# A change to a kernel

A Trainium2 kernel in raw Bass. Each change is traced through the code before it is run; then its result is given, and at the end why.

## The inputs

From the reference program:

~~~python
D_MODEL = 1024
BATCH = 1
SEQ = 512
DEPTH = 2
GRID_W = 64
CTX_LEN = 256
N_MIXERS = 2
N_ATTN_LAYERS = (DEPTH + N_MIXERS - 1) // N_MIXERS
N_RET_LAYERS = DEPTH // N_MIXERS
HEAD_DIM = 64
N_HEADS = D_MODEL // HEAD_DIM
N_KV_HEADS = N_HEADS // 4
GQA_GROUP = N_HEADS // N_KV_HEADS
WINDOW = 128
ATTN_BLOCK = 128
ATTN_PROJ = (N_HEADS + 2 * N_KV_HEADS) * HEAD_DIM
RET_HEADS = D_MODEL // 256
RET_QK_DIM = D_MODEL // RET_HEADS
RET_V_DIM = 2 * D_MODEL // RET_HEADS
RET_VWIDTH = 2 * D_MODEL
RET_CHUNK = 128
RET_PROJ = 2 * D_MODEL + 2 * RET_VWIDTH
D_FF = -(-8 * D_MODEL // (3 * 256)) * 256
ROPE_BASE = 10000.0
EPS = 1e-6
NEG_INF = -1e30
HY_WIDTH = D_MODEL // 4
HY_GROUPS = 4
ATT_WIDTH = D_MODEL // 2
ATT_HEADS = 4
ATT_HEAD_DIM = ATT_WIDTH // (2 * ATT_HEADS)
POOL_WINDOWS = (2, 4, 8, 16)
POOL_WIDTH = D_MODEL - HY_WIDTH - ATT_WIDTH
POOL_GROUP = POOL_WIDTH // len(POOL_WINDOWS)
IN_WIDTH = 3 * HY_WIDTH + 3 * ATT_WIDTH + POOL_WIDTH
ROPE_THETA = 500000.0
def setup_inputs(seed=0):
    out = dict(first_inputs(seed))
    for name, value in second_inputs(seed + 1).items():
        if name != "x":
            out[name + "_2"] = value
    return out
def setup_inputs(seed=0):
    import zlib
    import numpy as np
    out = dict(_drawn_inputs(seed))
    spreads = {}
    factors = {'norm1_g': 4.291,
     'norm2_g': 4.164,
     'attn_q_norm': 8.0,
     'attn_k_norm': 8.0,
     'attn_sink': 8.0,
     'ret_gn_g': 6.874,
     'hy_conv_b_2': 3.981,
     'hy_fb1_2': 5.807,
     'hy_freq1_2': 5.002,
     'hy_fb2_2': 4.341,
     'hy_freq2_2': 5.056,
     'att_lq1_2': 8.0,
     'att_lk1_2': 4.78,
     'att_lk2_2': 9.41,
     'att_subln_g_2': 3.531,
     'pool_b_2': 7.455,
     'pool_scale_2': 3.926,
     'moe_bgc_2': 5.582,
     'moe_bgf_2': 28.236,
     'ple_bg_2': 27.55,
     'att_lq2_2': 3.278}
    for name, (base, spread) in spreads.items():
        noise = np.random.default_rng([zlib.crc32(name.encode()), seed]).standard_normal(out[name].shape)
        drawn = base * np.exp(spread * noise) if base else spread * noise
        out[name] = jnp.asarray(drawn.astype(out[name].dtype))
    for name, factor in factors.items():
        out[name] = (out[name] * factor).astype(out[name].dtype)
    return out
~~~

## The kernel

This version passes the check below. Parts that the changes do not touch are left out, as marked.

~~~python
import itertools
import math
from contextlib import ExitStack
import numpy as np
import concourse.bass as bass
from concourse import mybir
from concourse.alu_op_type import AluOpType as ALU
F32 = mybir.dt.float32
F32R = mybir.dt.float32r
ACT = mybir.ActivationFunctionType
AX = mybir.AxisListType
P = 128
D = 1024
S = 512
L = 256
# ... lines 16 to 28 left out
ALPHA = (2 * 2) ** 0.25
# ... lines 30 to 33 left out
NR = 18432
# ... lines 35 to 48 left out
def _plan():
    plan = [("att", 20), ("ff0", 66), ("ret", 64), ("ff1", 66)]
    for i in range(2):
        plan += [(f"win{i}", 14), (f"wqa{i}", 4), (f"wqk{i}", 0, 1), ("dft", 0, 1), (f"wqk{i}", 1, 2), ("dft", 1, 4),
                 ("idft", 4), (f"wout{i}", 8), (f"ple{i}", 10)]
    return [(name, i) for name, *n in plan for i in range(*n)]
UNITS = _plan()
# ... lines 56 to 64 left out
    def then_inc(self, sem, by):
        return self
NOTHING = Nothing()
class Engine:
    def __init__(self, e):
        self.e, self.met, self.at = e, {}, ()
    def wait_ge(self, sem, value):
        if self.met.get(sem.name, 0) < value:
            self.met[sem.name] = value
            if self.e is not None:
                self.e.wait_ge(sem, value)
    def matmul(self, o, w, x, first, last):
        return NOTHING if self.e is None else self.e.matmul(o, w, x, start=first, stop=last)
# ... lines 78 to 80 left out
        return NOTHING if self.e is None else self.e.matmul(o, x, ident, start=first, stop=False, is_transpose=True)
# ... lines 82 to 85 left out
    def tensor_tensor(self, *a):
        return NOTHING if self.e is None else self.e.tensor_tensor(*a)
    def tensor_scalar(self, *a):
        return NOTHING if self.e is None else self.e.tensor_scalar(*a)
    def scalar_tensor_tensor(self, *a):
        return NOTHING if self.e is None else self.e.scalar_tensor_tensor(*a)
# ... lines 92 to 95 left out
    def reduce_max(self, o, x):
        return NOTHING if self.e is None else self.e.reduce_max(o, x, AX.X)
    def reduce_sum(self, o, x):
        return NOTHING if self.e is None else self.e.reduce_sum(o, x, AX.X)
    def memset(self, o, v):
        return NOTHING if self.e is None else self.e.memset(o, v)
# ... lines 102 to 106 left out
        return NOTHING if self.e is None else self.e.dma_start(o, i, cond=used)
# ... lines 108 to 115 left out
    def wait_count(self, sem, value):
        if self.e is not None:
            self.e.wait_ge(sem, value)
    def value_load(self, x, low, high):
        return 0 if self.e is None else self.e.value_load(x, min_val=low, max_val=high)
class Signal:
# ... lines 122 to 125 left out
    def done(self, *events, by=1):
        self.n += by
        for event in events:
            self.table[event] = self.n
        return self.sem, by
    def mark(self, event):
        self.table[event] = self.n
    def at(self, event):
        return self.sem, self.value(event)
    def value(self, event):
        return self.table[event] if self.sure else self.table.get(event, 0)
    def now(self):
        return self.sem, self.n
class Ring:
    def __init__(self, aps):
        self.aps, self.n, self.place, self.back, self.before = aps, 0, {}, {}, ()
# ... lines 142 to 147 left out
    def of(self, name):
        return self.aps[self.place.get(name, 0) % len(self.aps)]
# ... lines 150 to 152 left out
    def give(self, name, *counts):
        self.back[self.place.get(name, -1)] = counts
    def behind(self, name, q):
        return self.back.get(self.place[name] + 1 + q - len(self.aps), ())
def build(nc, io, out):
    ctx = ExitStack()
    with ctx:
# ... lines 160 to 171 left out
        RT = sb("RT", [P, NR], F32R)
        RTX = nc.alloc_sbuf_tensor_at("RTX", [P, NR], F32, offset=rt_at)
        RTF = RT[:, :].bitcast(F32)
# ... lines 175 to 193 left out
        VL = sb("VL", [P, 3072], F32R)
        HD = nc.dram_tensor("placed_in", (NQ * P, D), F32, kind="Internal").ap()
        OD = nc.dram_tensor("placed_out", (NQ * P, D), F32, kind="Internal").ap()
        PS = ctx.enter_context(nc.psum_tensor("PS", [P, 8, 512], F32))
        PSF = PS[:, :, :].rearrange("p a b -> p (a b)")
        XS = [XF[:, 0:4096].rearrange("p (k t) -> p k t", k=8), XF[:, 4096:6144].rearrange("p (k t) -> p k t", k=8)]
        class Pair:
            def __init__(self, at, tiles, n):
                def view(t, a):
                    return t[:, a:a + tiles * n].rearrange("p (k t) -> p k t", k=tiles)
                self.hi, self.lo = view(RT, at), view(RT, at + tiles * n)
                self.hf, self.lf = view(RTF, at), view(RTF, at + tiles * n)
            def pair(self, k, c=0, n=None):
                n = self.hi.shape[2] if n is None else n
                return self.hi[:, k, c:c + n], self.lo[:, k, c:c + n]
        HS = [Pair(0, 8, S), Pair(8192, 8, L)]
        XP = [(0, 0, S), (1, S, L)]
        XO = XP[:1]
        pe_done, act_done, dve_done, pool_done = (signal("s_" + n) for n in ("pe", "act", "dve", "pool"))
        prm_in, x_in, zero_out, placed, result_out = (signal(n) for n in ("l_prm", "l_x", "l_zero", "l_sc", "l_out"))
        const_in = {n: signal("l_" + n) for n in ("c_a", "c_f", "c_m", "pt0", "pt1")}
        xb_in, ob_out = ([signal(f"{n}{z}") for z in range(2)] for n in ("l_xb", "l_ob"))
        got_in = [signal(f"l_g{z}") for z in range(8)]
        ada_in = [signal(f"l_a{z}") for z in range(12)]
        unit_in = [[signal(f"l_q{n}{z}") for z in range(2)] for n in range(NQ)]
        in_free, out_free, first_in = signal("s_in"), signal("s_out"), signal("l_first")
        bank = ring([PS[:, i, :] for i in range(8)])
        small = [0]
        def sm(n):
            a = small[0]
            small[0] += n
            assert small[0] <= 488
            return SM[:, a:a + n]
        def scr(i, n=512):
            return SCR[:, i, 0:n]
        def pc(name, a=0, n=1):
            c = PCOLS[name][0] + a
            return PRM[:, c:c + n]
        EPS6, EPS5, ONE = sm(1), sm(1), sm(1)
        class Weights:
            def __init__(self):
                n = len(UNITS)
# ... lines 236 to 242 stand in the diff
                for u, (name, i) in enumerate(UNITS):
                    r = turn[0] % 2
                    turn[0] += 1
                    self.raw.append(r)
                    self.raw_before.append(held.get(("r", r)))
                    held[("r", r)] = u
                    p = None
                    if not self.plain[u]:
                        if name.startswith("win") and i == 13:
# ... lines 252 to 257 stand in the diff
                    self.part.append(p)
                    self.part_before.append(held.get(("p", p)))
                    if p is not None:
                        held[("p", p)] = u
                    if name.startswith("wout"):
                        held[("p", 3)] = u
                    if name.startswith("ple"):
# ... lines 265 to 270 stand in the diff
                self.high = 0
                self.next_low = 0
# ... lines 273 to 278 stand in the diff
                return pool_done.at(("lo", u))
        W = Weights()
        def load_unit(sp, u):
            name, i = UNITS[u]
            r, b = W.raw[u], W.raw_before[u]
            if b is not None:
                sp.wait_ge(*(pe_done.at(("unit", b)) if W.plain[b] else W.lo_done(b)))
            if (name, i) in (("win1", 0), ("win1", 1)):
                for g in range(6):
                    sp.wait_ge(*got_in[g].at(("g", 0, g // 2)))
            sp.dma_start(W.raw_aps[r], io[name][i]).then_inc(*W.raw_in[r].done(("raw", u), by=16))
        def hi_upto(act, event, last=len(UNITS)):
            while W.high < len(UNITS):
                u = W.high
                if u > last or W.left_at(u) > pe_done.value(event):
                    return
                W.high += 1
                if W.plain[u]:
                    continue
                hi = W.parts[W.part[u]][0]
                if W.part_before[u] is not None:
                    act.wait_ge(*pe_done.at(("unit", W.part_before[u])))
                act.wait_ge(*W.raw_in[W.raw[u]].at(("raw", u)))
                act.activation(hi, W.raw_aps[W.raw[u]], ACT.Copy).then_inc(*act_done.done(("hi", u)))
        def lo_upto(pool, event, last=len(UNITS)):
            while W.next_low < len(UNITS):
                u = W.next_low
                if W.plain[u]:
                    W.next_low += 1
                    continue
                if u > last or W.left_at(u) > pe_done.value(event):
                    return
                W.next_low += 1
                hi, lo = W.parts[W.part[u]]
                pool.wait_ge(*act_done.at(("hi", u)))
                pool.tensor_tensor(lo, W.raw_aps[W.raw[u]], hi.bitcast(F32), ALU.subtract).then_inc(*pool_done.done(("lo", u)))
        def next_unit(pe):
            W.u += 1
            u = W.u
            if W.plain[u]:
                pe.wait_ge(*W.raw_in[W.raw[u]].at(("raw", u)))
                return W.raw_aps[W.raw[u]]
            pe.wait_ge(*act_done.at(("hi", u)))
            pe.wait_ge(*W.lo_done(u))
            return W.parts[W.part[u]]
        def next_block(pe):
            if W.b == UB:
                W.unit, W.b = next_unit(pe), 0
            w = [x[:, W.b * P:(W.b + 1) * P] for x in W.unit]
            W.b += 1
            return w
        def left():
            return [("unit", W.u)] if W.b == UB else []
        def act_constants(act, name, place, at, event):
            src = io[name]
            act.dma_start(BF[:, at:at + src.shape[1]], src).then_inc(*const_in[place].done(event, by=16))
        def take_bank(pe, name, n=512):
            o = bank.take(name)[:, 0:n]
# ... lines 337 to 343 stand in the diff
                for j, _, n in parts:
                    if ready is not None:
                        for count in ready(k, j):
# ... lines 347 to 354 stand in the diff
                    m = pe.matmul(o, w[1], hi, False, k == kt - 1)
                    if events:
                        m.then_inc(*pe_done.done(*events))
        def pe_project_pair(pe, keys, parts, ready):
            outs = [[take_bank(pe, key + (j,), n) for j, _, n in parts] for key in keys]
            assert W.b == UB
            us = []
            for i, k in itertools.product(range(len(parts)), range(8)):
                j = parts[i][0]
                for z, key in enumerate(keys):
                    if i == k == 0:
                        us.append((next_unit(pe), W.u))
                    unit, u = us[z]
                    if z == 0:
                        for count in ready(k, j):
                            pe.wait_ge(*count)
                    events = [key + (j,), *([("unit", u)] if i == len(parts) - 1 else [])] if k == 7 else []
                    three(pe, outs[z][i], [x[:, k * P:(k + 1) * P] for x in unit], h_pair(k, j), k == 0, k == 7, events)
        def pe_outputs(pe, key, kt, parts, x, ready, order=None):
            order = order or range(kt)
            outs = [[take_bank(pe, key + (m, j), n) for j, _, n in parts] for m in range(2)]
            for k, m in itertools.product(range(kt), range(2)):
                w = next_block(pe)
                for j, _, n in parts:
                    for count in ready(order[k], j):
                        pe.wait_ge(*count)
                xs = [x(order[k], j) for j, _, n in parts]
                for o, (hi, lo) in zip(outs[m], xs):
                    pe.matmul(o, w[0], hi, k == 0, False)
                    pe.matmul(o, w[0], lo, False, False)
                for i, (o, (hi, lo)) in enumerate(zip(outs[m], xs)):
                    events = [key + (m, parts[i][0])] if k == kt - 1 else []
                    events += left() if i == len(parts) - 1 else []
                    t = pe.matmul(o, w[1], hi, False, k == kt - 1)
                    if events:
                        t.then_inc(*pe_done.done(*events))
            for m in range(2, 8):
                pe_project(pe, key + (m,), kt, parts, lambda k, j: x(order[k], j))
# ... lines 393 to 398 left out
        def h_pair(k, j):
            return HS[j].pair(k)
        def h_ready(s):
            return lambda k, j: [act_done.at(("hi", s, k, j)), (pool_done if k % 2 else dve_done).at(("lo", s, k, j))]
        def pe_tokens(pe, key, tl, us):
            j, c = (0, tl * P) if tl < 4 else (1, (tl - 4) * P)
            o = take_bank(pe, key)
            for k in range(8):
                w = [x.rearrange("p (k c) -> p k c", k=4)[:, k % 4, :] for x in us[k // 4]]
                three(pe, o[:, 0:256], HS[j].pair(k, c, P), w, k == 0, k == 7, [key] if k == 7 else ())
# ... lines 409 to 483 left out
        def dve_norm_lo(dve, s, k, j, n, B):
# ... lines 485 to 487 left out
            dve.scalar_tensor_tensor(HS[j].lo[:, k, :], h, B[:, k:k + 1], HS[j].hf[:, k, :], ALU.add, ALU.subtract).then_inc(
                *dve_done.done(("lo", s, k, j)))
            h_ring.give(("h", s, k, j), dve_done.now())
        def act_norm(act, s, k, j, n, B):
            h = h_ring.of(("h", s, k, j))[:, 0:n]
            act.wait_ge(*dve_done.at(("h", s, k, j)))
            act.activation(HS[j].hi[:, k, :], h, ACT.Identity, bias=B[:, k:k + 1]).then_inc(*act_done.done(("hi", s, k, j)))
# ... lines 495 to 497 left out
        def pool_norm(pool, s, k, j, n):
# ... lines 499 to 502 left out
            pool.tensor_tensor(HS[j].lo[:, k, :], h, HS[j].hf[:, k, :], ALU.subtract).then_inc(
                *pool_done.done(("lo", s, k, j)))
# ... lines 505 to 571 left out
        def sp_ada(sp, a, b):
            for m in range(a, b):
                if m >= 40:
                    sp.wait_ge(*pe_done.at(("ada", m - 8)))
                elif m >= 32:
                    sp.wait_ge(*pe_done.at(("q", 7, 1)))
                elif m >= 19:
                    sp.wait_ge(*pe_done.at(("ada", m - 3)))
                elif m >= 12:
# ... lines 581 to 725 left out
        QS = RT[:, 15360:18432].rearrange("p (h t) -> p h t", h=4)
# ... lines 727 to 751 left out
        def pe_head(pe, key, ks):
# ... lines 753 to 755 left out
            pe_project_to(pe, [bank.of(key + (j,))[:, 0:n] for j, _, n in XP], key, 8, XP, h_pair, h_ready("att"), ks)
        def pe_head_pair(pe, keys):
# ... lines 758 to 760 left out
            for z, k in PAIR_ORDER:
                if k == 0:
                    units.append((next_unit(pe), W.u))
                unit, u = units[z]
                w = [x[:, k * P:(k + 1) * P] for x in unit]
# ... lines 766 to 768 left out
                for o, (j, _, n) in zip(outs[z], XP):
                    hi, lo = h_pair(k, j)
                    pe.matmul(o, w[0], hi, k == 0, False)
                    pe.matmul(o, w[0], lo, False, False)
                for o, (j, _, n) in zip(outs[z], XP):
                    t = pe.matmul(o, w[1], h_pair(k, j)[0], False, k == 7)
                    if k == 7:
                        t.then_inc(*pe_done.done(keys[z] + (j,), *([("unit", u)] if j else [])))
        PAIR_ORDER = [(0, 0), (0, 1), (0, 2), (1, 0), (0, 3), (1, 1), (1, 2), (0, 4), (1, 3), (0, 5), (1, 4), (0, 6), (1, 5),
                      (0, 7), (1, 6), (1, 7)]
        def pe_project_to(pe, outs, key, kt, parts, x, ready, ks=None):
            for k in ks or range(kt):
                w = next_block(pe)
                for j, _, n in parts:
                    for count in ready(k, j):
                        pe.wait_ge(*count)
                for o, (j, _, n) in zip(outs, parts):
                    hi, lo = x(k, j)
                    pe.matmul(o, w[0], hi, k == 0, False)
                    pe.matmul(o, w[0], lo, False, False)
                for i, (o, (j, _, n)) in enumerate(zip(outs, parts)):
                    hi, lo = x(k, j)
                    events = [key + (j,)] if k == kt - 1 else []
                    events += left() if i == len(parts) - 1 else []
                    t = pe.matmul(o, w[1], hi, False, k == kt - 1)
# ... lines 794 to 871 left out
        def dve_head(dve, key):
            i = HEADS.index(key)
            for j, _, n in XP:
# ... lines 875 to 879 left out
                elif i >= 6:
# ... lines 881 to 905 left out
        def span(blk):
            lo, hi = (max(blk - 1, 0), min(blk + 2, 4)) if blk < 4 else (0, 0)
            return lo, hi, (hi - lo) * P
        def key_tiles(blk):
            lo, hi, nl = span(blk)
            return [4, 5] + list(range(lo, hi))
        def masked(blk, kt):
            return None if blk >= 4 or kt >= 4 or kt == blk else int(kt > blk)
# ... lines 914 to 917 left out
        def pe_max(pe, g, it):
            blk, hh = it // 4, it % 4
            lo, hi, nl = span(blk)
# ... lines 921 to 926 left out
            elif g:
# ... lines 928 to 933 left out
            if nl:
                t = pe.matmul(PSF[:, o + 512:o + 512 + nl], w, k[:, lo * P:hi * P], True, False)
                edges = [kt for kt in range(lo, hi) if masked(blk, kt) is not None]
                for kt in edges:
                    c = o + 512 + (kt - lo) * P
                    t = pe.matmul(PSF[:, c:c + P], IDR[:, :], MSR[:, masked(blk, kt), :], False, kt == edges[-1])
            t.then_inc(*pe_done.done(("ms", g, it)))
        def pe_scores(pe, g, t):
            blk, jt = TILES[t]
            kt, o = key_tiles(blk)[jt], PS[:, t % 3, :]
            c, q = kt * P, blk * P
# ... lines 945 to 952 left out
            if masked(blk, kt) is not None:
                pe.matmul(o, MSR[:, masked(blk, kt), :], IDR[:, :].unsqueeze(1).to_broadcast([P, 4, P]), False, False)
            pe.matmul(o, KHH[:, g, c:c + P], QS[:, :, q:q + P], False, False)
            pe.matmul(o, KLL[:, g, c:c + P], QS[:, :, q:q + P], False, True).then_inc(*pe_done.done(("st", g, t)))
        def pe_values(pe, g, t):
            blk, jt = TILES[t]
            kt, acc = key_tiles(blk)[jt], PS[:, 3 + blk % 2, :]
            a = 192 * (g // 2) + 64 * (g % 2)
            pe.wait_ge(*act_done.at(("exp", g, t)))
            pe.wait_ge(*act_done.at(("v", kt)))
            if jt == 0 and blk >= 2:
                pe.wait_ge(*dve_done.at(("sv", g, blk - 2)))
            elif jt == 0 and blk == 1 and g:
                pe.wait_ge(*dve_done.at(("x", "att", g - 1, 0, OUT_EARLY[g - 1] - 2)))
            pe.matmul(acc, VD[:, kt, a:a + P], PTB[t % 4], jt == 0, False).then_inc(*pe_done.done(("pv", g, t)))
# ... lines 968 to 971 left out
        def pe_att(pe):
# ... lines 973 to 985 left out
            pe_done.mark(("unit", W.u - 1))
            pe_done.mark(("unit", W.u))
# ... lines 988 to 1026 left out
        def pe_ada_pair(pe, m):
            if m == 24:
                pe.wait_ge(*act_done.at(("ada", 2)))
            elif m == 32:
# ... lines 1031 to 1033 left out
            elif m == 40:
# ... lines 1035 to 1038 left out
        def pe_next_head(pe, g, m, ks):
# ... lines 1040 to 1046 left out
            pe_project_to(pe, [PS[:, 6, :], PS[:, 7, 0:L]], key, 8, XP, h_pair, h_ready("att"), ks)
# ... lines 1048 to 1053 left out
        def pe_att_out(pe, g, m):
# ... lines 1055 to 1063 left out
            elif m == 0:
                pe.wait_ge(*dve_done.at(("sv", g, 5)))
                pe.wait_ge(*act_done.at(("hrr", ("q", 2 * g + 3), 0)))
            elif m == 1:
# ... lines 1068 to 1079 left out
        def act_att(act):
# ... lines 1081 to 1084 left out
            def values(tl):
                hi_upto(act, ("vt", tl), UNITS.index(("att", 7)))
# ... lines 1087 to 1274 left out
        def pool_att(pool):
# ... lines 1276 to 1284 left out
            lo_upto(pool, ("vt", 5), UNITS.index(("att", 7)))
# ... lines 1286 to 1315 left out
        def pool_fold(pool, g, blk):
            o, c = OP[g][0 if blk < 4 else 1], blk * P - (0 if blk < 4 else S)
            pool.wait_ge(*act_done.at(("o", g, blk)))
            pool.tensor_tensor(o.lo[:, :, c:c + P], SV[blk % 2].rearrange("p (a q) -> p a q", a=2), o.hf[:, :, c:c + P],
# ... lines 1320 to 1326 left out
        def pe_ff(pe, s, i, parts, following):
            rms_pe(pe, s, parts)
            for c, nf in enumerate(CHUNKS):
                for f in range(nf):
# ... lines 1331 to 1333 left out
                    pe_project(pe, (s, "gate", c, f), 8, parts, h_pair)
                    pe_project(pe, (s, "up", c, f), 8, parts, h_pair)
# ... lines 1336 to 1415 left out
        def pool_ff(pool, s, i, parts, before):
            rms_pool(pool, s, parts, before)
            for c, nf in enumerate(CHUNKS):
                for f in range(nf):
                    for j, _, n in parts:
                        lo_upto(pool, (s, "gate", c, f, j))
                    for j, _, n in parts:
                        pool.wait_ge(*act_done.at((s, "act", c, f, j)))
                        pool.tensor_tensor(A_PAIR[j].lo[:, f, :], act_ring.of((s, c, f, j))[:, 0:n], A_PAIR[j].hf[:, f, :],
# ... lines 1425 to 1437 left out
        vH, vHF, vLow = in_tiles(BFR, 5504, 6, 512), in_tiles(BFR, 5504, 6, 512).bitcast(F32), in_tiles(VL, 0, 6, 512)
        sH, sHF = in_tiles(BFR, 8576, 6, 512), in_tiles(BFR, 8576, 6, 512).bitcast(F32)
        sLow, ST = in_tiles(RT, 12288, 6, 512), in_tiles(RTX, 12288, 6, 512)
# ... lines 1441 to 1452 left out
        def pe_ret(pe):
            rms_pe(pe, "ret", XP)
            for h in range(4):
                for isk, m in ret_qk():
                    parts = XP if isk else XO
                    if h or isk:
                        pe_project(pe, ("rqk", h, isk, m), 8, parts, h_pair, h_ready("ret") if h == 0 and m == 0 else None)
                    elif m == 0:
                        pe_project_pair(pe, [("rqk", 0, 0, 0), ("rqk", 0, 0, 1)], XO, h_ready("ret"))
                for half in range(2):
# ... lines 1463 to 1465 left out
                    pe_done.mark(("unit", W.u - 1))
                    pe_done.mark(("unit", W.u))
# ... lines 1468 to 1477 left out
                for m in range(4):
                    pe_project(pe, ("rg", h, m), 8, XO, h_pair)
# ... lines 1480 to 1484 left out
                if h == 3:
                    pe_done.mark(("h used", "ret"))
                pe_outputs(pe, ("ret", "out", h), 4, XO, lambda k, j: YP.pair(k), lambda k, j: [pool_done.at(("ry", h, k))])
# ... lines 1488 to 1524 left out
        def act_ret(act):
            rms_act(act, "ret", XP, AB[1][0][1], "ff0")
            for h in range(4):
# ... lines 1528 to 1541 left out
                lf = lg[:, h:h + 1]
# ... lines 1543 to 1546 left out
                act.activation(CX, DIF[:, 256:896], ACT.Exp, scale=lf, bias=lgL[:, h:h + 1]).then_inc(*act_done.done())
# ... lines 1548 to 1596 left out
                for m in range(8):
                    hi_upto(act, ("ret", "out", h, m, 0))
                    if h == 3:
                        act_square(act, "ff1", m, 0, S, XS[0][:, m, :], dve_done.at(("x", "ret", 3, 0, m)))
        def dve_ret(dve):
            rms_dve(dve, "ret", XP, AB[1][0][0], AB[1][0][1], "ff0")
# ... lines 1603 to 1605 left out
            for h in range(4):
# ... lines 1607 to 1674 left out
                for m in range(8):
                    key = ("ret", "out", h, m, 0)
# ... lines 1677 to 1679 left out
                    dve.wait_ge(*dve_done.at(("x", "ret", h - 1, 0, m) if h else ("x", "ff0", 0, m)))
                    x = XS[0][:, m, :]
                    dve.scalar_tensor_tensor(x, bank.of(key), mods[1][:, 0, 16 + m:17 + m], x, ALU.mult, ALU.add).then_inc(
                        *dve_done.done(("x", "ret", h, 0, m), ("x", "ret", 0, m)))
# ... lines 1684 to 1715 left out
        def pool_ret(pool):
            rms_pool(pool, "ret", XP, "ff0")
            for h in range(4):
# ... lines 1719 to 1742 left out
                for e in range(4):
# ... lines 1744 to 1748 left out
                    pool.tensor_tensor(YP.lo[:, e, :], OS[e], YP.hf[:, e, :], ALU.subtract).then_inc(
                        *pool_done.done(("ry", h, e)))
                lo_upto(pool, ("rg", h, 3, 0))
                for m in range(8):
                    lo_upto(pool, ("ret", "out", h, m, 0))
        X = XS[0]
        def pe_layer_norm(pe, s):
# ... lines 1756 to 1759 left out
            pe.matmul(o, MEAN[1024][:, :], X[:, 7, :], False, True).then_inc(*pe_done.done(("mu", s)))
# ... lines 1761 to 1769 left out
        def act_layer_norm(act, s, b, before):
            act_table(act, ACT.Sqrt)
            for k in range(8):
                act_square(act, s, k, 0, S, X[:, k, :], dve_done.at(("c", s, k)))
# ... lines 1774 to 1777 left out
        def dve_layer_norm(dve, s, g, b, before):
            dve.wait_ge(*pe_done.at(("mu", s)))
            dve.wait_ge(*dve_done.now())
            for k in range(8):
                dve.tensor_tensor(X[:, k, :], X[:, k, :], bank.of(("mu", s)), ALU.subtract).then_inc(*dve_done.done(("c", s, k)))
# ... lines 1783 to 1796 left out
        def h_stage(i):
            return "ln0" if i == 0 else ("ln2", 0)
# ... lines 1799 to 1840 left out
        def unit_of(name, j):
            return UNITS.index((name, j))
# ... lines 1843 to 1848 left out
        def pe_mix(pe, i):
# ... lines 1850 to 1852 left out
            pe_project_pair(pe, [("u", i, 0), ("u", i, 1)], XO, h_ready(h_stage(i)))
            pe_hidden(pe, i, 1, HID[0][1])
            for m in range(2, 6):
                pe_project(pe, ("u", i, m), 8, XO, h_pair)
# ... lines 1857 to 1859 left out
            for c in range(2):
                pe_project(pe, ("pu", i, c), 8, XO, h_pair)
            for m in (0, 4):
                pe_project(pe, ("qk", i, m), 8, XO, h_pair)
            for half in range(2):
# ... lines 1865 to 1867 left out
                pe_done.mark(("unit", W.u - 1))
                pe_done.mark(("unit", W.u))
# ... lines 1870 to 1878 left out
            for m in (1, 5, 2, 6):
                pe_project(pe, ("qk", i, m), 8, XO, h_pair)
            pe_attention2(pe, i)
            pe_done.mark(("h used", h_stage(i)))
            pe_outputs(pe, ("wo", i), 8, XO, lambda k, j: Y2.pair(k), lambda k, j: [pool_done.at(("y", i, k))], OUT_ORDER)
# ... lines 1884 to 1910 left out
        def pe_forward(pe, i, n, a):
# ... lines 1912 to 1926 left out
            if a:
                t.then_inc(*pe_done.done(("ft", i, m, cs), *([("unit", at)] if cs else [])))
        def pe_back(pe, i, z):
# ... lines 1930 to 1936 left out
            t.then_inc(*pe_done.done(("unit", W.u), ("back", i, z)))
        def pe_late_head(pe, i, m):
            pe.wait_ge(*(act_done.at(("vn", i)) if m == 3 else act_done.at(("qk", i, 3))))
            for k in range(8):
                w = next_block(pe)
                events = [("qk", i, m, 0)] if k == 7 else []
                three(pe, PS[:, 0, :], w, HS[0].pair(k), k == 0, k == 7, events + left())
# ... lines 1944 to 1994 left out
        def pe_turn2(pe, i, h, j):
# ... lines 1996 to 1998 left out
            elif h < 3:
# ... lines 2000 to 2023 left out
        def act_mix(act, i):
# ... lines 2025 to 2029 left out
            for m in range(6):
# ... lines 2031 to 2036 left out
                elif m >= 2:
# ... lines 2038 to 2134 left out
        def act_rot(act, i, m, x, last=len(UNITS)):
# ... lines 2136 to 2160 left out
        def dve_mix(dve, i):
# ... lines 2162 to 2164 left out
            dve.wait_ge(*pool_done.at(("lo", h_stage(i), 7, 0)))
# ... lines 2166 to 2298 left out
        def dve_plus_alpha_h(dve, m, y, held, event):
            x = X[:, m, :]
            dve.scalar_tensor_tensor(x, HS[0].hf[:, m, :], ALPHA, y, ALU.mult, ALU.add).then_inc(*dve_done.done())
            if held is not None:
                bank.give(held, dve_done.now())
            dve.wait_ge(*dve_done.now())
            dve.scalar_tensor_tensor(x, HS[0].lf[:, m, :], ALPHA, x, ALU.mult, ALU.add).then_inc(*dve_done.done(event))
# ... lines 2306 to 2367 left out
        def pool_put(pool, i, k, x):
            pool.wait_ge(*act_done.at(("y", i, k)))
            pool.tensor_tensor(Y2.lo[:, k, :], x, Y2.hf[:, k, :], ALU.subtract).then_inc(*pool_done.done(("y", i, k)))
        def pool_rot(pool, i, m, last=len(UNITS)):
# ... lines 2372 to 2409 left out
                    n, q = it - 1, 2 * ((it - 1) % 2) + 1
                    p = PB[(2 * n + 1) % 6]
                    pool.wait_ge(*dve_done.at(("rs2", i, n)))
                    pool.tensor_scalar(p, p, rs2[:, q:q + 1], 1.0, ALU.mult, ALU.mult).then_inc(*pool_done.done(("p1", i, n)))
                if it - 1 in QK_AT:
                    pool_rot(pool, i, QK_AT[it - 1])
                if it in (13, 17):
                    h = (it - 13) // 4
                    pool_put(pool, i, 2 + h, ON[h])
            lo_upto(pool, ("back", i, 2), unit_of(f"wout{i}", 0))
            for c in range(2):
                pool_put(pool, i, c, HYO[c])
            lo_upto(pool, ("back", i, 3), unit_of(f"wout{i}", 1))
            for h in (2, 3):
                pool_put(pool, i, 2 + h, ON[h % 2])
            for m in range(8):
                lo_upto(pool, ("wo", i, m, 0))
        LTB = XF[:, 5912:6073]
        UNIT, TURN, AWAY = LTB[:, 128:129], LTB[:, 129:145], LTB[:, 145:161]
        PT = Pair(16384, 2, S)
        PTS = [BF[:, 4776 + 512 * z:5288 + 512 * z] for z in range(2)]
        LGS = scr(4)
        LGT = SM[:, 512:592].rearrange("p (a c) -> p a c", a=4)
        def region(a, n):
            return SM[:, a + 128:a + 128 + n]
        gmx, oh, gw = region(464, 4), region(468, 16), region(484, 4)
        fs, e16 = region(488, 16), region(504, 16)
        m1, m2, a1, a2 = region(584, 4), region(588, 4), region(592, 16), region(608, 16)
        w1, w2, nf = region(688, 4), region(692, 4), region(696, 4)
        M1s, M2s, CM, QQ = (SM[:, c:c + 64] for c in (832, 896, 960, 1024))
        NBL, TOT, ZZ = SM[:, 512:528], SM[:, 576:592], [SM[:, 528:552], SM[:, 552:576]]
        pos = SM[:, 512:520]
        VALUES = QQ[:, 30:33]
        sig_ring = ring([scr(0), scr(1), scr(2), scr(3)])
        TOK = [flat[:, 2560:3584], flat[:, 3584:4608], RTX[:, 14336:15360], RTX[:, 15360:16384]]
        def v4(z):
# ... lines 2446 to 2452 stand in the diff
            hi_upto(act, key)
            s = sig_ring.take(("sg", i, m))
            for count in sig_ring.empty(("sg", i, m)):
                act.wait_ge(*count)
            act.wait_ge(*pe_done.at(key))
            act.activation(s, bank.of(key), ACT.Sigmoid, bias=pc("pleb", 8 * i + m)).then_inc(*act_done.done(("sg", i, m)))
            bank.give(key, act_done.now())
            hi_upto(act, ("ep", i, m, 0))
        def dve_embed(dve, i, m):
            s = sig_ring.of(("sg", i, m))
            dve.wait_ge(*act_done.at(("sg", i, m)))
            dve.wait_ge(*pe_done.at(("ep", i, m, 0)))
            dve.tensor_tensor(s, bank.of(("ep", i, m, 0)), s, ALU.mult).then_inc(*dve_done.done())
            bank.give(("ep", i, m, 0), dve_done.now())
            dve.wait_ge(*dve_done.now())
            dve_plus_alpha_h(dve, m, s, None, ("x", ("ln2", i), m))
            sig_ring.give(("sg", i, m), dve_done.now())
        def pool_embed(pool, i, m):
            lo_upto(pool, ("eg", i, m, 0))
            lo_upto(pool, ("ep", i, m, 0))
        def pe_route(pe, i):
            s = ("ln1", i)
            o = take_bank(pe, ("lg", i))
            pe.wait_ge(*pool_done.at(("wg", i)))
            gate = take_bank(pe, ("eg", i, 0, 0))
            for k in range(8):
                for count in h_ready(s)(k, 0):
                    pe.wait_ge(*count)
                three(pe, o[0:20, :], [WG[:, z, 20 * k:20 * k + 20] for z in range(2)], HS[0].pair(k), k == 0, k == 7,
                      [("lg", i)] if k == 7 else ())
                w = next_block(pe)
                three(pe, gate, w, HS[0].pair(k), k == 0, k == 7, ([("eg", i, 0, 0)] if k == 7 else []) + left())
            o = take_bank(pe, ("lgT", i))
            pe.wait_ge(*act_done.at(("lg", i)))
            for tl in range(4):
                t = pe.transpose(o[:, 20 * tl:20 * tl + 20], LGS[0:20, tl * P:tl * P + P], IDT[0:20, 0:20])
                if tl < 2:
                    t.then_inc(*(in_free, out_free)[tl].done(("first", i)))
# ... lines 2491 to 2499 left out
            for tl in range(4):
                for z in range(2):
                    o = take_bank(pe, ("tk", i, tl, z))
                    for q in range(4):
                        k = 4 * z + q
                        pe.matmul(o[:, q * P:q * P + P], HS[0].hi[:, k, tl * P:tl * P + P], IDR[:, :], True, False)
                        t = pe.matmul(o[:, q * P:q * P + P], HS[0].lo[:, k, tl * P:tl * P + P], IDR[:, :], False, True)
# ... lines 2507 to 2547 left out
        def dve_route(dve, i):
# ... lines 2549 to 2616 left out
            for m in range(4):
                dve_embed(dve, i, m)
# ... lines 2619 to 2647 left out
            found, held = QQ[:, 24:27], QQ[:, 27:29]
# ... lines 2649 to 2663 left out
            dve.scalar_tensor_tensor(before[:, 2, FIRST:16], sums[:, FIRST:16], UNIT, some[:, FIRST:16], ALU.is_equal, ALU.mult
                                     ).then_inc(*dve_done.done())
            for n, z in enumerate((1, 2, 4, 8)):
                x, y = ranks[n % 2], ranks[1 - n % 2]
                tt(y[:, 8:24], x[:, 8:24], x[:, 8 - z:24 - z], ALU.add)
                own()
            dve.reduce_sum(found, before).then_inc(*dve_done.done())
            ts(ranks[1][:, 0:1], ranks[0][:, 23:24], -1.0, None, ALU.add, None)
            own()
            tt(found[:, 1:2], found[:, 1:2], ranks[1][:, 0:1], ALU.min)
            own()
            ts(after[:, 0, :], ranks[0][:, 7:23], found[:, 1:2], -float(len(PLACES)), ALU.subtract, ALU.is_le)
            dve.scalar_tensor_tensor(after[:, 1, :], TURN, found[:, 1:2], AWAY, ALU.is_le, ALU.mult).then_inc(*dve_done.done())
            own()
            tt(after[:, 0, :], after[:, 0, :], size, ALU.mult)
            own()
            dve.reduce_sum(held, after).then_inc(*dve_done.done())
            own()
            ts(held[:, 0:1], held[:, 0:1], 0.375, MAGIC, ALU.add, ALU.add)
            ts(found[:, 0:1], found[:, 0:1], 15.0, None, ALU.min, None)
            own()
            dve.scalar_tensor_tensor(VALUES[:, 0:1], found[:, 2:3], 16.0, found[:, 0:1], ALU.mult, ALU.add).then_inc(*dve_done.done())
            ts(VALUES[:, 1:2], held[:, 1:2], 0.0, None, ALU.add, None)
            own()
            ts(held[:, 0:1], held[:, 0:1], 1.0 + i * (NQ + 3) - MAGIC, None, ALU.add, None)
            own()
            dve.scalar_tensor_tensor(held[:, 0:1], found[:, 1:2], 3.0, held[:, 0:1], ALU.is_ge, ALU.add).then_inc(*dve_done.done())
            own()
            dve.scalar_tensor_tensor(VALUES[:, 2:3], found[:, 1:2], 4.0, held[:, 0:1], ALU.is_ge, ALU.add).then_inc(
                *dve_done.done(("un", i)))
            dve_embed(dve, i, 4)
            turned = bank.of(("un", i))[0:1, 0:12 * NQ]
            dve.wait_ge(*pe_done.at(("un", i)))
            dve.tensor_copy(EXR.rearrange("p (j c) -> p c j", c=3), turned.rearrange("p (c j) -> p c j", c=3)).then_inc(
                *dve_done.done())
            dve.tensor_copy(EXA, turned[:, 4 * NQ:8 * NQ]).then_inc(*dve_done.done(("route", i)))
# ... lines 2700 to 2712 stand in the diff
                pool.tensor_tensor(PT.lo[:, z, :], PTS[z], PT.hf[:, z, :], ALU.subtract).then_inc(*pool_done.done(("pt", i, z)))
            for m in range(4):
                pool_embed(pool, i, m)
            pool.wait_ge(*dve_done.at(("pos", i)))
            pool.wait_ge(*zero_out.at("all"))
            for tl in range(4):
                pool.wait_ge(*dve_done.at(("tk", i, tl)))
                pool.wait_ge(*act_done.at(("tk", i, tl)))
                for z in range(2):
                    rows = bass.IndirectOffsetOnAxis(PLACE[:, 4 * z + tl:4 * z + tl + 1], 0)
                    pool.indirect_dma_start(HD, rows, TOK[tl], None).then_inc(*placed.done(("sc", i), by=16))
            for m in range(4, 8):
                pool_embed(pool, i, m)
        EXR, EXA = SM[0:1, 832:832 + 12 * NQ].bitcast(mybir.dt.int32), SM[0:1, 976:976 + 4 * NQ].bitcast(mybir.dt.int32)
        XB = [XF[:, 4096:5120], XF[:, 5120:6144]]
        XT = [flat[:, a:a + 1024].rearrange("p (k t) -> p k t", k=8) for a in (2048, 0)]
        AT = [flat[:, 1024 + 256 * z:1280 + 256 * z].rearrange("p (k t) -> p k t", k=2) for z in range(2)]
        HV = [flat[:, 3072 + 256 * z:3328 + 256 * z] for z in range(2)]
        OB = [RTX[:, 6144 + 1024 * z:7168 + 1024 * z] for z in range(2)]
        GOT = [BF[:, 2728 + 1024 * z:3752 + 1024 * z] for z in range(4)] + [BF[:, 10024:11048], BF[:, 11048:12072]] + XB
        COPIES = [[RTX[:, 14336 + 1024 * z:15360 + 1024 * z] for z in range(3)], [RTX[:, 17408:18432], RAW[:, 0, :], RAW[:, 1, :]]]
        def sp_experts(sp, i):
            unit = {}
            def load(j, z):
                a, size, sem = ((0, 4096, in_free), (4096, 2048, out_free))[z]
                if not z:
                    c = 3 * (j % 4 * NQ + j // 4)
                    unit[j] = (*sp.registers(f"unit{i}_{j}_", EXR[:, c:c + 2], 2, (31, max(PLACES))),
                               sp.value_load(EXR[:, c + 2:c + 3], 1, 2 * NQ + 6))
                row, to, free = unit[j]
                sp.wait_count(sem.sem, free)
                sp.dma_if(row // 16, ALL[:, bass.ds(to + a, size)], io[f"moe{i}"][bass.ds(row % 16, 1), :, a:a + size].rearrange(
                    "a p f -> (a p) f")).then_inc(*unit_in[j // 4][z].done((i, j // 4, z), by=16))
            def units(n):
                return range(4 * n, min(4 * n + 4, NUNIT))
# ... lines 2748 to 2769 left out
        def wait_copy(eng, i, n, u):
# ... lines 2771 to 2775 left out
            eng.wait_ge(*pe_done.at(("step", i) + before if before else ("ep", i, 7, 0)))
# ... lines 2777 to 2785 left out
        def pe_step(pe, i, n, u, outs, x, first, last, events):
# ... lines 2787 to 2792 left out
            for z in range(2):
                for g in range(4):
                    w = copies(n, u)[g - 1][:, 512 * z:512 * z + 512] if g else ALL[:, bass.ds(pe.at[n] + 1024 * u + 512 * z, 512)]
                    t = pe.matmul(outs[z][32 * g:32 * g + 32, :], x[z][:, 32 * g:32 * g + 32], w, first[z], last[z])
                    if z and not g and u in (3, 5):
                        t.then_inc(*(in_free if u == 3 else out_free).done())
# ... lines 2799 to 2846 left out
        def pe_end(pe, i):
            pe.wait_ge(*dve_done.at(("x", ("ln2", i), 7)))
            for tl in range(4):
                for z in range(2):
                    o = take_bank(pe, ("xw", i, tl, z))
                    for q in range(4):
                        pe.transpose_first(o[:, q * P:q * P + P], X[:, 4 * z + q, tl * P:tl * P + P], IDT[:, :], q == 0)
# ... lines 2854 to 2879 left out
        def act_turn_block(act, i, n):
            if n == 1:
                act.wait_ge(*dve_done.at(("x", ("ln2", i), 7)))
# ... lines 2883 to 2912 left out
        def act_experts(act, i):
            act.wait_ge(*dve_done.at(("route", i)))
            act.at = act.registers(f"at{i}_", EXA[:, 3 * NQ:4 * NQ], NQ, [max(PLACES)] * NQ)
            for n, u in STEPS:
# ... lines 2917 to 2919 left out
                elif u == 1 and n >= 2:
                    act_way_out(act, i, n - 2)
                elif u == 3 and n:
                    act_hidden_turned(act, i, n - 1)
                elif u == 5 and n + 1 < NQ:
# ... lines 2925 to 2946 left out
        def result_part(eng, done, pair, n):
            eng.wait_ge(*pe_done.at(("xn", 1, pair, n)))
            g, b = ln_parts("ln2", 1)
            for k in (2 * n, 2 * n + 1):
                x = bank.of(("xn", 1, pair, n))[:, k % 2 * 256:k % 2 * 256 + 256]
                o = X[:, k, 256 * pair:256 * pair + 256]
# ... lines 2953 to 2961 left out
        def sp_result(sp):
            for pair, n in [(0, 0), (0, 1), (0, 2), (0, 3), (1, 0), (1, 2), (1, 1), (1, 3)]:
                sp.wait_ge(*(act_done if pair and n < 2 else dve_done).at(("out", pair, n)))
                x = X[:, 2 * n:2 * n + 2, 256 * pair:256 * pair + 256]
                sp.dma_start(out[:, 2 * n:2 * n + 2, 256 * pair:256 * pair + 256], x).then_inc(*result_out.done("all", by=16))
            sp.wait_ge(*result_out.at("all"))
        def dve_experts(dve, i):
            dve.wait_ge(*dve_done.at(("route", i)))
            dve.at = dve.registers(f"at{i}_", EXA[:, NQ:3 * NQ], 2 * NQ, [max(PLACES)] * 2 * NQ)
            for n, u in STEPS:
# ... lines 2972 to 2976 left out
                elif (n, u) == (NQ - 1, 4):
                    dve_way_in(dve, i, n)
                elif u == 0 and n >= 2:
# ... lines 2980 to 3052 left out
        def pe_program(pe):
# ... lines 3054 to 3056 left out
            pe_ff(pe, "ff0", 0, XP, "ret")
            pe_ret(pe)
            pe_ff(pe, "ff1", 1, XO, "ln0")
# ... lines 3060 to 3065 left out
        def act_program(act):
# ... lines 3067 to 3070 left out
            act_ff(act, "ff0", 0, XP, "att", "ret", True)
# ... lines 3072 to 3074 left out
            act_ff(act, "ff1", 1, XO, "ret", "ln0", False)
            act_layer_norm(act, "ln0", ln_parts("ln0", 0)[1], "ff1")
            for i in range(2):
# ... lines 3078 to 3081 left out
                if i == 0:
                    act_norms(act, ("ln2", i), ln_parts("ln2", i)[1], ("ln1", i))
            act_result(act)
        def dve_program(dve):
# ... lines 3086 to 3088 left out
            dve_ff(dve, "ff0", 0, XP, "att", "att", "ret", True)
            dve_ret(dve)
            dve_ff(dve, "ff1", 1, XO, "ret", "ret", "ln0", False)
            dve_layer_norm(dve, "ln0", *ln_parts("ln0", 0), "ff1")
            for i in range(2):
# ... lines 3094 to 3097 left out
                if i == 0:
                    dve_norms(dve, ("ln2", i), *ln_parts("ln2", i), ("ln1", i))
        def pool_program(pool):
# ... lines 3101 to 3104 left out
            pool_ff(pool, "ff1", 1, XO, "ret")
            pool_layer_norm(pool, "ln0", "ff1")
            for i in range(2):
# ... lines 3108 to 3111 left out
                if i == 0:
                    pool_layer_norm(pool, ("ln2", i), ("ln1", i))
        def sp_program(sp):
            ada_after = {0: (12, 16), 3: (16, 19), 7: (19, 32), 18: (32, 48)}
            sp_ada(sp, 0, 12)
            first = UNITS.index(("ff0", 0))
            for u, (name, i) in enumerate(UNITS):
                if name.startswith("ple") and i == 3:
                    sp_first_experts(sp, int(name[3:]), (0, 1))
                if name.startswith("ple") and i == 5:
                    sp_first_experts(sp, int(name[3:]), (2,))
                load_unit(sp, u)
                if name.startswith("ple") and i == 9:
# ... lines 3125 to 3144 left out
def shape_constants():
# ... lines 3146 to 3162 left out
    sg = np.where(p < 64, 1, -1)[:, None]
    w = np.arange(896)[None] - 384 - p[:, None]
    c["c_l1"] = np.concatenate(
        [np.cos(a[0]), np.cos(a[1]), np.sin(a[0]) * sg, np.sin(a[1]) * sg,
# ... lines 3167 to 3181 left out
    for m in range(2):
        rows = []
        for g in range(2):
            wn = (2, 4, 8, 16)[2 * m + g]
            lo = np.clip(t - wn // 2, 0, S - 1)
            hi = np.clip(t + wn // 2 - 1, 0, S - 1)
            rows.append(np.repeat((1.0 / (hi - lo + 1))[None], 64, 0))
# ... lines 3189 to 3234 left out
def layouts(a):
# ... lines 3236 to 3256 left out
    for n, (at, w) in PCOLS.items():
# ... lines 3258 to 3269 left out
    g["ret"] = _units(cat([b for h in range(4) for b in (
# ... lines 3271 to 3278 left out
    for i in range(2):
# ... lines 3280 to 3295 left out
        g[f"ple{i}"] = _units(cat([wg_, wp], 1).reshape(-1, P, P))
# ... lines 3297 to 3321 left out
~~~

## The check

Each version is built for the chip and then run in the instruction-level simulator with its race detector on. The run must end, and the outputs must be finite and agree with the reference within bounds. A version can fail by a data race, a semaphore race, a deadlock, NaN or inf, wrong values, a read of memory that it has not written, or a refusal by the build. The simulator fills memory that was never written with NaN and refuses most reads of bytes that still belong to an earlier tile.

## Change 1, to the kernel above

~~~diff
--- before.py
+++ after.py
@@ -236,7 +236,8 @@
                 self.raw_aps = [RAW[:, i, :] for i in range(2)]
                 self.raw_in = [signal(f"l_w{i}") for i in range(2)]
                 self.parts = [(WH[:, i, :], WL[:, i, :]) for i in range(3)] + [
-                    (RT[:, a:a + 1024], RT[:, a + 1024:a + 2048]) for a in (13312, 15360, 16384)]
+                    (RT[:, a:a + 1024], RT[:, a + 1024:a + 2048]) for a in (13312, 15360, 16384)] + [
+                    (VL[:, 0:1024], VL[:, 1024:2048])]
                 self.plain = [name in ("dft", "idft") for name, i in UNITS]
                 self.raw, self.part, self.raw_before, self.part_before = [], [], [], []
                 turn, held = [0, 0], {}
@@ -252,6 +253,8 @@
                             p = 3
                         elif name == "ret" and i % 16 == 7:
                             p = 5
+                        elif name.startswith("ple") and i >= 8:
+                            p = (6, 5)[i - 8]
                         else:
                             p = turn[1] % 3
                             turn[1] += 1
@@ -265,6 +268,8 @@
                         held[("p", 4)] = u
                     if name == "ff0":
                         held[("p", 5)] = u
+                    if name == "ret":
+                        held[("p", 6)] = u
                 self.restart()
             def restart(self):
                 self.u, self.b = -1, UB
@@ -273,6 +278,7 @@
             def left_at(self, u):
                 p, b = self.part_before[u], self.raw_before[u]
                 return max(0 if p is None else pe_done.value(("unit", p)),
+                           pe_done.value(("unit", u - 3)) if UNITS[u][0].startswith("ple") else 0,
                            pe_done.value(("unit", b)) if b is not None and self.plain[b] else 0,
                            pe_done.value(("eo", 0, NQ - 1, 1)) if UNITS[u][0] == "win1" else 0)
             def lo_done(self, u):
@@ -337,7 +343,7 @@
             for count in bank.empty(name):
                 pe.wait_ge(*count)
             return o
-        def pe_project(pe, key, kt, parts, x, ready=None):
+        def pe_project(pe, key, kt, parts, x, ready=None, freed=None):
             outs = [take_bank(pe, key + (j,), n) for j, _, n in parts]
             for k in range(kt):
                 w = next_block(pe)
@@ -347,8 +353,11 @@
                             pe.wait_ge(*count)
                 xs = [x(k, j) for j, _, n in parts]
                 for o, (hi, lo) in zip(outs, xs):
-                    pe.matmul(o, w[0], hi, k == 0, False)
-                    pe.matmul(o, w[0], lo, False, False)
+                    a = pe.matmul(o, w[0], hi, k == 0, False)
+                    b = pe.matmul(o, w[0], lo, False, False)
+                    if k == freed:
+                        a.then_inc(*in_free.done(("w", key)))
+                        b.then_inc(*out_free.done(("w", key)))
                 for i, (o, (hi, lo)) in enumerate(zip(outs, xs)):
                     events = [key + (parts[i][0],)] if k == kt - 1 else []
                     events += left() if i == len(parts) - 1 else []
@@ -2446,7 +2455,7 @@
             return z.rearrange("p (a c) -> p a c", a=4)
         def pe_embed(pe, i, m):
             if m:
-                pe_project(pe, ("eg", i, m), 8, XO, h_pair)
+                pe_project(pe, ("eg", i, m), 8, XO, h_pair, None, 4 if m == 6 else None)
             pe_project(pe, ("ep", i, m), 2, XO, lambda k, j: PT.pair(k), lambda k, j: [pool_done.at(("pt", i, k))])
         def act_embed(act, i, m):
             key = ("eg", i, m, 0)
@@ -2700,13 +2709,22 @@
             bank.give(("un", i), dve_done.now())
             dve_embed(dve, i, 5)
             dve_embed(dve, i, 6)
-            dve.wait_ge(*pe_done.at(("ep", i, 7, 0)))
-            dve.memset(found[:, 0:1], 0.0).then_inc(*in_free.done(("w", i)))
-            dve.memset(found[:, 1:2], 0.0).then_inc(*out_free.done(("w", i)))
-            dve_embed(dve, i, 7)
-            dve.wait_ge(*dve_done.at(("x", ("ln2", i), 7)))
+            x = X[:, 7, :]
+            dve.tensor_scalar(x, HS[0].hf[:, 7, :], ALPHA, None, ALU.mult).then_inc(*dve_done.done())
+            dve.wait_ge(*dve_done.now())
+            dve.scalar_tensor_tensor(x, HS[0].lf[:, 7, :], ALPHA, x, ALU.mult, ALU.add).then_inc(*dve_done.done())
+            dve.wait_ge(*dve_done.now())
+            dve.wait_ge(*pe_done.at(("eg", i, 7, 0)))
             dve.memset(found[:, 0:1], 0.0).then_inc(*in_free.done(("h", i)))
             dve.memset(found[:, 1:2], 0.0).then_inc(*out_free.done(("h", i)))
+            t = sig_ring.of(("sg", i, 7))
+            dve.wait_ge(*act_done.at(("sg", i, 7)))
+            dve.wait_ge(*pe_done.at(("ep", i, 7, 0)))
+            dve.tensor_tensor(t, bank.of(("ep", i, 7, 0)), t, ALU.mult).then_inc(*dve_done.done())
+            bank.give(("ep", i, 7, 0), dve_done.now())
+            dve.wait_ge(*dve_done.now())
+            dve.tensor_tensor(x, x, t, ALU.add).then_inc(*dve_done.done(("x", ("ln2", i), 7)))
+            sig_ring.give(("sg", i, 7), dve_done.now())
         def pool_route(pool, i):
             for z in range(2):
                 pool.wait_ge(*act_done.at(("pt", i, z)))
~~~

### Trace

1. The hunks, in order.
 - `self.parts` gains a seventh entry, index 6: `VL[:, 0:1024]`, `VL[:, 1024:2048]`.
 - Units `ple` 8 and 9 take `p = (6, 5)[i - 8]`, so unit 8 uses part 6 and unit 9 uses part 5.
 - `held[("p", 6)] = u` is set for `ret` units.
 - `left_at` gains `pe_done.value(("unit", u - 3))` for `ple`. It decides where a conversion is emitted.
 - `pe_project` gains `freed`. At `k == freed` its first two matmuls increment `in_free` and `out_free`.
 - `pe_embed` passes `freed = 4` for m = 6.
 - `dve_route` drops the two "w" memsets, moves the "h" memsets to after `("eg", i, 7, 0)`, and spells out embed 7 with the addition reordered.

2. The block arithmetic comes first. A unit is 1024 columns, so 8 blocks of 128. Per m, `eg` takes 8 blocks and `ep` takes 2. Eight values of m give 80 blocks, which is 10 units and agrees with `(f"ple{i}", 10)`. `eg` m begins at block 10m. For m = 6, k = 4 is block 64, the first of unit 8. Unit 8 covers blocks 64 to 71. Unit 9 covers 72 to 79: `eg` 7 at k = 2..7, then both `ep` 7 blocks.

3. Does the early "w" release weights still in use? The Trainium skill's TensorE page states that MATMULs start and complete in program order. The increment at block 64 therefore follows every matmul of units 0 to 7. Only units 8 and 9 remain, and those no longer live in `WH`/`WL`. For that region the signal closes.

4. Can the counts of `in_free` be met by different increments? "first" comes from a PE transpose, "w" from a later PE matmul, and "h" from DVE after `dve.wait_ge(*pe_done.at(("eg", i, 7, 0)))`, which follows "w" on PE. That is three increments in a chain, matching `1.0 + i * (NQ + 3)`. The `pe_step` increments come later. Whether they can overtake "h" depends on left-out lines, but "h" now sits earlier in DVE's order than before, so the change does not loosen it.

5. Is embed 7 on DVE sound? `x` is written by `tensor_scalar`, waited with `now()`, then updated with the low part and waited again. `t` waits for the activation and for `ep` 7, and the multiply is waited before the last add. The formula is ALPHA*hi + ALPHA*lo + s*ep, as in `dve_plus_alpha_h`, differing only in rounding order. All operands are legal: one PSUM input at most. This closes.

6. Part 6: who else uses `VL[:, 0:2048]`? `vLow` is `in_tiles(VL, 0, 6, 512)`, a `ret` buffer. The hold on the last `ret` unit puts a PE wait in front of the first conversion of unit 8. Any use of `VL` in the mixer lies in left-out lines. No printed line contradicts the new use.

7. Part 5: which bytes? The entries after the three `WH`/`WL` pairs are built with `a in (13312, 15360, 16384)`, at indices 3, 4 and 5. Part 5 is therefore hi = `RT[:, 16384:17408]` and lo = `RT[:, 17408:18432]`. The embedding stage has `PT = Pair(16384, 2, S)`. With `tiles * n` = 2 * 512 = 1024, `PT.hi` is RT 16384..17408 and `PT.lo` is RT 17408..18432. The two cover exactly the same bytes.

8. Is `PT` still live when unit 9 is converted? `pe_embed` runs `pe_project(pe, ("ep", i, m), 2, XO, lambda k, j: PT.pair(k), ...)` for every m, so `PT` is read at blocks 8, 9, 18, 19 and so on to 58, 59 (m = 5), 68, 69 (m = 6) and 78, 79 (m = 7). `PT` is filled once per i, its low part in `pool_route`. It is needed up to block 79, and unit 9's weights are needed from block 72.

9. Does any wait order the overwriting against those reads? The conversion in `hi_upto` waits for `("unit", self.part_before[u])`, and for part 5 that holder is a `ret` unit when i = 0 (the `ff0` hold lies earlier). That finished long before. It also waits for `("raw", 9)`. The raw slots alternate, so 9 follows 7, and `load_unit` waits for `W.lo_done(7)`. Unit 7 in the three-way ring waits for PE to finish unit 4, block 39. None of this reaches blocks 58 or 68.

10. Does the emission position help? `left_at(9)` is at least the value of unit 6, which ends at block 55, `eg` 5 k = 5. `hi_upto(act, ("eg", i, 5, 0))` satisfies it and stands in `act_embed` ahead of `act.wait_ge(*pe_done.at(key))`. The newest PE completion ACT has certainly waited for there is `eg` 4, block 47. So ACT writes RT 16384..17408 with no order against the `PT.hi` reads of `ep` 5 and `ep` 6. `left_at` emits no wait by itself; it only places the instruction.

11. The low half repeats this. `lo_upto` makes Pool wait only for `("hi", 9)`, then writes RT 17408..18432 over `PT.lo`, read by the same `ep` matmuls. The Trainium skill's architecture page says engines run in parallel and synchronize only through semaphores, so nothing else orders ACT or Pool against PE.

12. What happens at m = 7? PE waits for hi and lo of unit 9 before block 72, so its `PT` reads at 78 and 79 come after the overwriting. They are ordered, but they multiply unit 9's weights in place of the embedding: finite wrong numbers in embed 7 on every schedule. For i = 1 the holder of part 5 is unit 9 of `ple0`, also long finished, so the same collision recurs.

13. Weighing: the semaphore counts and the DVE rewrite close. Part 5 overlays `PT` while it is live. The unordered writes against `ep` 5 and `ep` 6 would meet the race detector before outputs are compared, and the wrong values of `ep` 7 come behind. The forecast is a data race in SBUF between the ACT or Pool conversion of unit 9 and the PE reads of `PT`.

Verdict before the run: it fails with a data race (chance of passing: 4 in 100).

### Result

The version failed with a data race.

~~~text
RaceCondition: Single-core race (core 0)
WRITE(RT) without proper synchronization with prior op READ(RT) which is PE instruction #10880, but this WRITE is only synchronized with PE instructions through #10877.
Prior Instruction I-22707 :  PE Matmult out=[dt.float32@PS_set+3072:[[4096, 128], [1, 512]]] in=[dt.float32r@RT_set+16384:[[18432, 128], [1, 512]], dt.float32r@WL_set+2048:[[3072, 128], [1, 128]]] start_tensor_calc=False stop_tensor_calc=False tile_size=(128, 128) tile_position=(0, 0) 
Current Instruction I-8275 : ACT Activation wait:S[l_w1]>=2096 out=[dt.float32r@RT_set+16384:[[18432, 128], [1, 1024]]] in=[dt.float32@RAW_set+1024:[[2048, 128], [1, 1024]], 0, 1, 0] func=ActivationFunctionType.Copy  update:S[s_act]++1
~~~

## Trying a fix

Steps 7 to 10 found this fault. The ACT Copy into `RT_set+16384`, 1024 wide, is unit 9's part 5; its `l_w1` count 2096 is the 131st load of that slot. PE #10880 reads `PT.hi` k = 0. Unit 9 needs bytes outside `PT`; part 6 supplies them.

~~~diff
--- before.py
+++ after.py
@@ -255,5 +255,5 @@
                             p = 5
                         elif name.startswith("ple") and i >= 8:
-                            p = (6, 5)[i - 8]
+                            p = 6
                         else:
                             p = turn[1] % 3
~~~

Both units leave `WH`/`WL` and `PT` alone. `part_before` of unit 9 becomes unit 8, so ACT waits for block 71 and Pool follows ACT. `left_at` lets `hi_upto` emit this before ACT's `eg` 7 wait, while PE reaches block 71 without unit 9, so no deadlock appears. The remaining risks are a left-out use of `VL`, now read until block 79, and a fault in the earlier releases that the first race hid. Chance of passing: 77 in 100.

The patched version passed the check.

The run confirms that unit 9 in part 6 clears the race, and that units 8 and 9 can share `VL[:, 0:2048]` in the simulator; the patched version was not run on a chip. The patch cures the fault and keeps the early "w" and "h". It gives up an overlap: unit 9's conversion waits for PE to finish unit 8. No run tested the other hunks alone.

## Why change 1 failed

The deciding rule is in the code, where two names cover the same bytes of `RT`, and in the Trainium skill: engines synchronize only through semaphores. `part_before` orders a conversion behind the last unit recorded in `held` for its part, and knows nothing of `PT`. Before the change units 8 and 9 took the three `WH`/`WL` parts, so no `ple` conversion touched `PT`.

A chip is harmed: PE waits for unit 9 before block 72, so `ep` 7 at blocks 78 and 79 reads weights in place of `PT` whatever the timing (not run).

The trace in hindsight. The forecast was right, by the true cause: steps 7 to 10 decide it, with the address match, the continuing reads and the missing wait.

Steps 10 and 13 name too late a pair. "the `PT.hi` reads of `ep` 5 and `ep` 6" misses `ep` 4 at blocks 48 and 49, also after block 47. PE #10880 is three matmuls past #10877. Its weights at `WL_set+2048` are the first block of a unit in part 2. `turn[1]` stands at 239 before `ple0`, so units 0, 3 and 6 take part 2. Of these only unit 6 starts on a `PT.hi` k = 0 read, so the reported read is block 48, in `ep` 4.

Step 12's second fault, overwritten `PT` at `ep` 7, is absent from the patched version, where unit 9 leaves `RT`.

Step 6 rested on left-out lines for `VL`, and step 4 on left-out lines for the `in_free` counts. The patched version keeps unit 8 in `VL`, the early "w" and the DVE "h" code, and its passing run bears out both steps in the simulator.

To carry over. When a change parks weights in a borrowed region, compare its bytes with every view of them, under any tensor name, that is live while the weights are written or kept. Where they overlap, check that the write is ordered after the last use of that view, directly or through other waits, and not just after the slot's previous holder.
